# A change to a kernel

A Trainium2 kernel in Tile. Each change is traced through the code before it is run; then its result is given, and at the end why.

## The inputs

From the reference program:

~~~python
D_MODEL = 1024
BATCH = 1
SEQ = 256
DEPTH = 1
MEM_LEN = 256
POOL_WIDTH = D_MODEL // 2
POOL_WINDOWS = (2, 4, 8, 16)
POOL_GROUP = POOL_WIDTH // len(POOL_WINDOWS)
ATTN_WIDTH = D_MODEL - POOL_WIDTH
ATTN_HEAD_DIM = 64
ATTN_HEADS = ATTN_WIDTH // ATTN_HEAD_DIM
IN_WIDTH = POOL_WIDTH + 3 * ATTN_WIDTH
MOBA_BLOCK = 256
MOBA_TOPK = 3
Q_CHUNK = 16
XATTN_HEADS = 4
XATTN_HEAD_DIM = D_MODEL // XATTN_HEADS
D_FF = -(-8 * D_MODEL // (3 * 256)) * 256
DEEPNORM_ALPHA = (2.0 * DEPTH) ** 0.25
DEEPNORM_BETA = (8.0 * DEPTH) ** -0.25
LN_EPS = 1e-5
kernel_name = "hymba_pool_moba_deepnorm_layer"
_drawn_inputs = setup_inputs
def setup_inputs(seed: int = 0) -> dict:
    key = jax.random.key(seed)
    ks = jax.random.split(key, 20)
    f32 = jnp.float32
    nrm = lambda k, shape, s: jax.random.normal(k, shape, f32) * s
    L, D = DEPTH, D_MODEL
    return {
        "x": nrm(ks[0], (BATCH, SEQ, D), 1.0),
        "mem": nrm(ks[1], (BATCH, MEM_LEN, D), 1.0),
        "w_in": nrm(ks[2], (L, D, IN_WIDTH), D ** -0.5),
        "w_pool": nrm(ks[3], (L, len(POOL_WINDOWS), POOL_GROUP, POOL_GROUP), POOL_GROUP ** -0.5),
        "pool_scale": 1.0 + nrm(ks[4], (L, POOL_WIDTH), 0.02),
        "w_out": nrm(ks[5], (L, D, D), D ** -0.5 * DEEPNORM_BETA),
        "ln1_g": 1.0 + nrm(ks[6], (L, D), 0.02),
        "ln1_b": nrm(ks[7], (L, D), 0.02),
        "w_xq": nrm(ks[8], (L, D, D), D ** -0.5),
        "w_xkv": nrm(ks[9], (L, D, 2 * D), D ** -0.5),
        "w_xo": nrm(ks[10], (L, D, D), D ** -0.5 * DEEPNORM_BETA),
        "ln2_g": 1.0 + nrm(ks[11], (L, D), 0.02),
        "ln2_b": nrm(ks[12], (L, D), 0.02),
        "w_gate": nrm(ks[13], (L, D, D_FF), D ** -0.5),
        "w_up": nrm(ks[14], (L, D, D_FF), D ** -0.5),
        "w_down": nrm(ks[15], (L, D_FF, D), D_FF ** -0.5 * DEEPNORM_BETA),
        "ln3_g": 1.0 + nrm(ks[16], (L, D), 0.02),
        "ln3_b": nrm(ks[17], (L, D), 0.02),
    }
def setup_inputs(seed=0):
    import zlib
    import numpy as np
    out = dict(_drawn_inputs(seed))
    spreads = {}
    factors = {'pool_scale': 8.0,
     'ln1_b': 2.761,
     'ln2_g': 2.728,
     'ln2_b': 2.769,
     'ln3_g': 2.861,
     'ln3_b': 2.874}
    for name, (base, spread) in spreads.items():
        noise = np.random.default_rng([zlib.crc32(name.encode()), seed]).standard_normal(out[name].shape)
        drawn = base * np.exp(spread * noise) if base else spread * noise
        out[name] = __import__('jax').numpy.asarray(drawn.astype(out[name].dtype))
    for name, factor in factors.items():
        out[name] = (out[name] * factor).astype(out[name].dtype)
    return out
~~~

## The kernel

This version passes the check below. Parts that the changes do not touch are left out, as marked.

~~~python
# ... lines 1 to 4 stand in the diff
from concourse.masks import make_identity
from concourse._compat import with_exitstack
F32 = mybir.dt.float32
F32R = mybir.dt.float32r
AF = mybir.ActivationFunctionType
OP = mybir.AluOpType
AX = mybir.AxisListType
P = 128
D = 1024
S = 256
T = S // P
KD = D // P
CW = 256
# ... lines 18 to 21 left out
NFC = DFF // CW
WINDOWS = (2, 4, 8, 16)
PADW = 16
ALPHA = 2.0 ** 0.25
EPS = 1e-5
NEG = -3.0e38
RAW_BUFS, W_BUFS, LATE_BUFS = 7, 8, 1
A8_BUFS = 11
# ... lines 30 to 35 stand in the diff
LAST = DOWN[-2:]
ALL = slice(None)
CUT = 640
def r32(t):
    return t.bitcast(F32)
class Stream:
    def __init__(self, nc, raw_pool, pool):
        self.nc, self.raw_pool, self.pool = nc, raw_pool, pool
        self.fourth, self.held_raw = {}, {}
        self.src, self.raws, self.tiles, self.homes = [], [], [], []
        self.loads, self.splits = {}, {}
        self.used, self.held = 0, True
        self.pace, self.asked = 1, 0
        self.cuts, self.casts = {}, {}
        self.late, self.ahead = None, W_BUFS
    def add(self, src, parts=2):
        n = src.shape[1] // parts
        first = len(self.src)
        self.src += [src[:, i * n:(i + 1) * n, :] for i in range(parts)]
        return range(first, len(self.src))
    def add_fourth(self, src, of):
        number = len(self.src)
        self.src.append(src)
        self.fourth[number] = of
        self.held_raw[of] = number
        return number
    def before(self, number, load):
        self.loads.setdefault(number, []).append(load)
# ... lines 64 to 74 left out
                raw = self.raw_pool.tile(self.shape(i), F32, tag="raw", name=f"w{i}r")
# ... lines 76 to 86 left out
        self.late, self.ahead = (len(self.tiles), pool), W_BUFS + LATE_BUFS + 1
    def fetch_ahead(self):
        while len(self.raws) < len(self.src):
            i, done = len(self.raws), len(self.tiles)
            waiting = [j for j in range(len(self.homes), i)
# ... lines 92 to 95 left out
    def prepare(self, upto, eng=None):
        nc = self.nc
        while len(self.tiles) < min(upto, len(self.src)):
            i = len(self.tiles)
            src = self.src[i]
            for split in self.splits.pop(i, []):
                split()
            self.fetch(i + 1, nc.sync)
            raw = self.raws[i]
            shape = self.shape(i)
            pool = self.pool
            tags = [{"tag": "hi"}, {"tag": "lo"}]
            if self.late and (i - self.late[0]) % self.ahead < LATE_BUFS:
                pool = self.late[1]
            elif self.late and (i - self.late[0]) % self.ahead == LATE_BUFS:
                pool, tags = self.spare, [{"tag": "pair", "bufs": 3}] * 2
            hi = pool.tile(shape, F32R, name=f"w{i}h", **tags[0])
            lo = pool.tile(shape, F32R, name=f"w{i}l", **tags[1])
            for group in self.casts.get(i, [[slice(None)]]):
                for s in group:
                    nc.scalar.copy(hi[:, :, s], raw[:, :, s])
                if i + 1 in self.fourth:
                    self.fetch(i + 2, nc.sync)
                    nxt = self.raws[i + 1]
                    nc.vector.tensor_add(nxt[:, 0], self.raws[self.fourth[i + 1]][:, 0], nxt[:, 1])
                s = slice(group[0].start, group[-1].stop)
                (eng or nc.vector).tensor_sub(lo[:, :, s], raw[:, :, s], r32(hi[:, :, s]))
            self.tiles.append((hi, lo))
            self.fetch_ahead()
# ... lines 125 to 127 left out
    def get(self, numbers, k):
        n = self.src[numbers[0]].shape[1]
        self.prepare(numbers[k // n] + 1)
        self.asked += 1
        if not self.held and self.asked % self.pace == 0:
            self.prepare(min(self.used + self.ahead, len(self.tiles) + 1))
        return self.parts_of(numbers, k)
    def parts_of(self, numbers, k):
        n = self.src[numbers[0]].shape[1]
        hi, lo = self.tiles[numbers[k // n]]
        return hi[:, k % n, :], lo[:, k % n, :]
    def rows(self, numbers):
        return sum(self.src[i].shape[1] for i in numbers)
    def done(self, numbers, k):
        n = self.src[numbers[0]].shape[1]
        if k % n == n - 1:
            self.used += 1
# ... lines 145 to 151 stand in the diff
    dram = ctx.enter_context(tc.tile_pool(name="dram", bufs=1, space=bass.MemoryType.DRAM))
    rp = ctx.enter_context(tc.tile_pool(name="raw", bufs=RAW_BUFS, side="right"))
    wp = ctx.enter_context(tc.tile_pool(name="weights", bufs=W_BUFS))
    ap = ctx.enter_context(tc.tile_pool(name="acts", bufs=A8_BUFS))
    sp = ctx.enter_context(tc.tile_pool(name="small", bufs=3))
    pa = ctx.enter_context(tc.tile_pool(name="pacc", bufs=4, space=bass.MemoryType.PSUM))
    pb = ctx.enter_context(tc.tile_pool(name="pmisc", bufs=4, space=bass.MemoryType.PSUM))
    ctx.enter_context(tc.manual_schedule())
    early = ctx.enter_context(ExitStack())
    ep = early.enter_context(tc.tile_pool(name="early", bufs=1))
    def a8(name, dt=F32):
        return ap.tile([P, KD, S], dt, tag="a8", name=name)
    def bank(name):
        return pb.tile([P, 512], F32, tag="b", name=name)
    def accbank(name):
        return pa.tile([P, 512], F32, tag="acc", name=name)
    ws = Stream(nc, rp, wp)
    ws.spare = sp
    def cols(w, c):
        return ws.add(w[c])
    def rows(w, k0, c0, nk=1, width=D):
        return ws.add(w[k0 * P:(k0 + nk) * P, c0:c0 + width].rearrange("(k p) n -> p k n", p=P), 1)
# ... lines 174 to 183 left out
    c_v = [ws.add(block(w_qkv, (KD + i) * P * 1024, (2, 512)), 1) for i in range(KD // 2)]
    ws.cuts[0] = [(slice(0, 256), nc.scalar), (slice(256, 512), nc.scalar)]
    ws.casts[0] = [[slice(0, 128), slice(128, 256)], [slice(256, 512)]]
    c_u = [cols(w_u, c) for c in range(2)]
    c_xk = [cols(w_xk, c) for c in range(4)]
    mix_z = dram.tile([P, 2, len(MIXED), 512], F32, name="mix_z")
    mix_w = dram.tile([P, len(MIXED), 512], F32, name="mix_w")
    c_mix = [{}, {}]
    for j in range(len(MIXED)):
        c_mix[j]["y"] = ws.add(w_mix[:, 0:2, j, :], 1)[0]
        c_mix[j]["z"] = ws.add(mix_z[:, :, j, :], 1)[0]
    c_mix[0]["o"] = ws.add(w_mix[:, 3, :, :], 1)[0]
    for j in range(len(MIXED)):
        c_mix[j]["w"] = ws.add_fourth(mix_w[:, j:j + 1, :], c_mix[j]["y"])
# ... lines 198 to 204 stand in the diff
    c_dn = {}
    for j, c in enumerate(SUMMED):
        add = {"y": lambda: ws.add(w_sum[:, 0:2, j, :], 1)[0],
               "o": lambda: ws.add(w_sum[:, 3, j:min(j + 2, len(SUMMED)), :], 1)[0],
               "w": lambda: ws.add_fourth(sum_w[:, j:j + 1, :], c_dn[c]["y"]),
               "z": lambda: ws.add(sum_z[:, :, j, :], 1)[0]}
        c_dn[c] = {}
        for what in "ozyw" if c == SUMMED[-1] else "yowz" if j % 2 == 0 else "ywz":
            c_dn[c][what] = add[what]()
    for c in LAST:
        c_dn[c] = [ws.add(w_down[k * P:(k + 1) * P, :].rearrange("(k p) n -> p k n", p=P), 1)[0]
                   for k in (2 * c, 2 * c + 1)]
    xt = ap.tile([P, T, D], F32, tag="a8", name="xt")
    class Both:
        def __init__(self, name):
            self.tiles = [ap.tile([P, KD // 2, 2, S], F32R, tag="a8", name=f"{name}{i}") for i in range(2)]
        def parts(self, k, n, ts=ALL):
            t, j = self.tiles[k // 4], k % 4
            return t[:, j:j + n, 0, ts], t[:, j:j + n, 1, ts]
        def pair(self, k, ts=ALL):
            t, j = self.tiles[k // 4], k % 4
            return t[:, j, 0, ts], t[:, j, 1, ts]
        def both(self, k):
# ... lines 228 to 234 stand in the diff
    ws.homes += [home[1][:, 0:1, :], home[1][:, 1:2, :], home[1][:, 2:4, :]]
    def load_xt(k, n=2):
        nc.sync.dma_start(xr[:, k:k + n, :], block(x_t, k * P * S, (n, S)))
# ... lines 238 to 246 stand in the diff
    psc = pool_w[:, 4 * P:]
    def load_pool():
        nc.sync.dma_start(pool_w, w_pool)
    gb, gbs = {}, {}
    def load_norm(tag, i, v):
        def load():
            if i not in gbs:
                gbs[i] = ap.tile([P, 2, D], F32, tag="a8", name=f"gb{i}")
# ... lines 255 to 261 stand in the diff
        nc.sync.dma_start(mix_z, w_mix[:, 1:3])
        nc.sync.dma_start(mix_w, w_mix[:, 1])
    def load_first():
        gbs[1] = ap.tile([P, 2, D], F32, tag="a8", name="gb1")
# ... lines 266 to 274 stand in the diff
    def begin_sums(i):
        js = slice(i * THIRD, (i + 1) * THIRD)
        nc.sync.dma_start(sum_z[:, :, js], w_sum[:, 1:3, js])
    def begin_second(i):
        js = slice(i * THIRD, (i + 1) * THIRD)
        nc.sync.dma_start(sum_w[:, js], w_sum[:, 1, js])
    for i, c in enumerate((1, 2, 8)):
        ws.before(c_gu[c][0], lambda i=i: begin_sums(i))
        ws.before(c_gu[c][2], lambda i=i: begin_second(i))
    def add_to(dst, src):
        nc.gpsimd.dma_start(dst, src, accum_op=OP.add, max_dma_last_dim=8192)
    def add_quarters(i):
        js = slice(i * THIRD, (i + 1) * THIRD)
        add_to(sum_z[:, :, js], w_sum[:, 2:4, js])
        add_to(sum_w[:, js], sum_z[:, 1, js])
    ident = cp.tile([P, P], F32, name="ident")
# ... lines 291 to 307 left out
    def three(ps, w, y, start, stop, part=False):
        (wa, wb), (ya, yb) = w, y
        nc.tensor.matmul(ps, wa, ya, start=start, stop=False, skip_group_check=part)
        nc.tensor.matmul(ps, wa, yb, start=False, stop=False, skip_group_check=part)
        nc.tensor.matmul(ps, wb, ya, start=False, stop=stop, skip_group_check=part)
    def pair(hl, *ix):
        return hl[0][ix], hl[1][ix]
    def proj_both(pss, numbers, yT, group=KD):
        for k0 in range(0, KD, group):
            for k in range(k0, k0 + group):
                hi, _ = ws.get(numbers, k)
# ... lines 319 to 322 left out
            for k in range(k0, k0 + group):
                _, lo = ws.parts_of(numbers, k)
# ... lines 325 to 331 left out
    def proj_n(pss, numbers, yT, last=True):
# ... lines 333 to 338 left out
    def proj_rows(acc, chunks, get, pieces, first, last, free, again=False):
        last_k = sum(ws.rows(numbers) for numbers in chunks) - 1
        k0 = 0
        for numbers in chunks:
            nk = ws.rows(numbers)
            for t in sorted({piece[0] for piece in pieces}):
                for j in range(nk):
                    k = k0 + j
                    y = pair(get(k), ALL, slice(t * P, (t + 1) * P))
                    hi, lo = ws.get(numbers, j)
                    for piece in pieces:
                        if piece[0] == t:
                            s = slice(*piece[1:])
                            three(acc[piece], y, (hi[:, s], lo[:, s]), first and k == 0, last and k == last_k,
                                  again)
                    if free and t == pieces[-1][0]:
                        ws.done(numbers, j)
                    yield
            k0 += nk
    def run(gen, n=None):
        while n is None or n > 0:
            if next(gen, gen) is gen:
                return False
            n = None if n is None else n - 1
        return True
    def split(h, l, ps):
        nc.scalar.copy(h, ps)
        nc.vector.tensor_sub(l, ps, r32(h))
    def split_scaled(h, l, ps, scale):
        nc.scalar.mul(h, ps, scale)
        nc.vector.scalar_tensor_tensor(l, ps, scale, r32(h), op0=OP.mult, op1=OP.subtract)
    def transpose_tok(dst, tok, t, k0):
        ps = bank("tp")
        for k in range(4):
# ... lines 373 to 378 stand in the diff
        ps = bank("busy")
        spark = nc.const_aps.tensor(0.0, [P, P], F32)
        for _ in range(n):
            nc.tensor.matmul(ps[:, :P], spark, spark, start=True, stop=True)
    qk = [(accbank if i < 4 else bank)(f"pqk{i}") for i in range(8)]
    def keep_qk(i):
        dst, ps = qkT[:, i, :], qk[i]
        if i < 4:
            nc.scalar.mul(dst, ps[:, S:], HD ** -0.5)
            nc.vector.scalar_tensor_tensor(dst, ps[:, :S], HD ** -0.5, dst, op0=OP.mult, op1=OP.add)
        else:
            nc.scalar.copy(dst, ps[:, S:])
            nc.vector.tensor_add(dst, ps[:, :S], dst)
    def product_qk(k):
        x_hi, x_lo = xT.pair(k)
        first, last = k == 0, k == KD - 1
# ... lines 395 to 431 left out
        ws.before_split(c_qk[k][0], lambda k=k: split_xt(k))
# ... lines 433 to 449 left out
    ws.held = False
    for k in range(KD):
        ws.held = k >= 6
        product_qk(k)
    ws.held = False
    def exps(dst, src, mx, sign=1.0):
        sm = sp.tile([P, 2], F32, name="sm", bufs=6)
        for j in range(2):
            nc.scalar.activation(dst[:, j, :], src[:, j, :], AF.Exp, bias=mx[:, j:j + 1], scale=sign,
                                 accum_out=sm[:, j:j + 1])
        return sm
    def scaled(dst, sm):
        nc.vector.reciprocal(sm, sm)
        for j in range(2):
            nc.vector.tensor_scalar(dst[:, j, :], dst[:, j, :], sm[:, j:j + 1], None, op0=OP.mult)
    def negmax(src):
        mx = sp.tile([P, 2], F32, name="mx", bufs=6)
        nc.vector.tensor_reduce(mx, src, op=OP.max, axis=AX.X, negate=True)
        return mx
    probs = {}
    def scores(hq, t):
# ... lines 471 to 479 left out
        for j in range(2):
            pr = sp.tile([P, 2, S], F32, name="pr", bufs=PR_BUFS)[:, :, :w]
# ... lines 482 to 487 left out
        for pr, sm in todo:
            scaled(pr, sm)
    cT = ap.tile([P, 2, 4, S], F32R, tag="a8", name="cT")
    forms = ap.tile([P, len(MIXED), 8, P], F32, tag="a8", name="forms")
    pts, mixed = {}, {}
# ... lines 493 to 497 left out
    def add_forms(q, eng=nc.vector):
        eng.tensor_sub(q[..., 4:6, :], q[..., 0:2, :], q[..., 1:4:2, :])
        eng.tensor_sub(q[..., 6, :], q[..., 5, :], q[..., 0, :])
        eng.tensor_add(q[..., 7, :], q[..., 2, :], q[..., 6, :])
    def mix_forms(i):
        t = ap.tile([P, 2, 8, P], F32R, tag="a8", name=f"mix{i}")
        mixed[i] = t[:, 0], t[:, 1]
# ... lines 505 to 519 left out
    def attend(hp):
        s0, s1 = pts[hp]
        po = bank("po")
# ... lines 523 to 527 left out
        hi, lo = home_of(4 + hp)
# ... lines 529 to 545 left out
    def mix_pool(g):
        pm = bank("pm")
        nc.tensor.matmul(pm[:, :S], pool_w[:, g * P:(g + 1) * P], upad[:, g, PADW:], start=True, stop=True)
        hi, lo = home_of(g)
# ... lines 550 to 553 left out
    def do_v():
        pieces = [(t, 0, 512) for t in range(T)]
        acc = {piece: accbank("pv") for piece in pieces}
        yield from proj_rows(acc, c_v, xT.pair, pieces, True, True, True)
        for piece in pieces:
# ... lines 559 to 572 left out
        for f, ps in enumerate(pss):
            nc.scalar.copy(hi[:, f], ps[:, :S])
        for f, ps in enumerate(pss):
            nc.vector.tensor_sub(left[:, f], ps[:, :S], r32(hi[:, f]))
        for f, ps in enumerate(pss):
            nc.vector.tensor_add(lo[:, f], ps[:, S:], left[:, f])
    def do_xk():
        for c in range(4):
            pss = [accbank("pxk") for _ in range(2)]
            yield from proj_both(pss, c_xk[c], mT, KD if c else 4)
            left = sp.tile([P, 2, S], F32, name="xkl", tag="pr", bufs=PR_BUFS)
            split_both(*[y[:, 2 * c:2 * c + 2, :] for y in xkT], left, pss)
    v, u, xk = do_v(), do_u(), do_xk()
    ws.pace = 3
# ... lines 587 to 607 left out
    ws.held = True
# ... lines 609 to 611 left out
    ws.held = False
# ... lines 613 to 619 left out
    ws.pace = 2
# ... lines 621 to 626 left out
    for i in range(len(MIXED)):
        mix_forms(i)
    run(xk)
    ws.pace = 1
    early.close()
    late = ctx.enter_context(tc.tile_pool(name="late", bufs=LATE_BUFS))
    rows_of = {}
# ... lines 634 to 640 stand in the diff
            self.st = sp.tile([P, 4, 6], F32, name="st")
            self.n = 0
        def add(self, c0, c1, acc):
            self.sum(c0, c1, acc)
            self.measure(c0, c1)
        def sum(self, c0, c1, acc):
            s = slice(c0, c1)
            nc.vector.scalar_tensor_tensor(self.r[:, s], self.tok[:, s], ALPHA, acc, op0=OP.mult, op1=OP.add)
        def measure(self, c0, c1, src=None):
            nc.vector.bn_stats(self.st[:, self.n, :], self.r[:, c0:c1] if src is None else src)
            if self.n == 0:
                squares = self.st[:, 0, 2:3]
                nc.vector.tensor_scalar(squares, squares, EPS * D, None, op0=OP.add)
            self.n += 1
        def stats(self):
            self.mv = sp.tile([P, 2], F32, name="mv")
            nc.vector.bn_aggr(self.mv, self.st[:, :self.n, :])
            self.rs = sp.tile([P, 1], F32, name="rs")
            nc.gpsimd.tensor_tensor(self.rs, self.mv[:, 1:2], mhalf, op=OP.pow)
        def centre(self, c0, c1, src=None):
            s = slice(c0, c1)
            r = self.r[:, s]
            nc.vector.scalar_tensor_tensor(r, r if src is None else src, self.mv[:, 0:1], gb["g", self.i][:, s],
                                           op0=OP.subtract, op1=OP.mult)
        def scale(self, c0, c1):
            s = slice(c0, c1)
            nc.vector.scalar_tensor_tensor(self.dst[:, s], self.r[:, s], self.rs, gb["b", self.i][:, s],
                                           op0=OP.mult, op1=OP.add)
        def scale_rows(self, c0, c1):
            s = slice(c0, c1)
            nc.scalar.activation(self.dst[:, s], self.r[:, s], AF.Copy, bias=0.0, scale=self.rs)
# ... lines 672 to 677 stand in the diff
                self.centre(*half)
            for half in HALVES:
# ... lines 680 to 701 stand in the diff
                return got
    h1 = ap.tile([P, T, D], F32, tag="a8", name="h1")
# ... lines 704 to 719 stand in the diff
            ws.next()
    class Shared:
        def __init__(self, norms, m):
            self.norms, self.m = norms, m
            self.sums = [sp.tile([P, 512], F32, name=name, tag="pr", bufs=PR_BUFS) for name in ("m1", "u2", "u3")]
        def residual(self, t, half, y):
            norm, s = self.norms[t], slice(*half)
            nc.vector.scalar_tensor_tensor(norm.r[:, s], norm.tok[:, s], ALPHA, y, op0=OP.mult, op1=OP.add)
        def combine(self, *rows):
            m, (m1, u2, u3) = self.m, self.sums
            lower, upper = HALVES
            if 0 in rows:
                nc.scalar.copy(m1, m[1])
                self.residual(0, lower, m[1])
                nc.vector.tensor_add(u2, m[6], m1)
                self.residual(0, upper, m[5])
            if 1 in rows:
                nc.vector.tensor_add(u3, m[7], u2)
                self.residual(1, upper, m[5])
            for t in rows:
                r = self.norms[t].r[:, slice(*upper)]
                nc.vector.tensor_sub(r, r, (u2, u3)[t])
            if 1 in rows:
# ... lines 743 to 759 stand in the diff
        shared.combine(t)
        for half in HALVES:
            add(norm, *half, until(mix)[1])
            norm.measure(*half)
        if t == 0:
            norm.stats()
            for half in HALVES:
                norm.centre(*half)
# ... lines 768 to 773 stand in the diff
        ws.next()
    norm.finish()
    h1T = Both("h1T")
    xv = [ap.tile([P, T, D], F32R, tag="a8", name=f"xv{i}") for i in range(2)]
    def do_xv():
        acc = {piece: accbank("xv") for piece in PIECES}
        yield from proj_rows(acc, c_xv, mT.pair,
                             PIECES, True, True, True)
        for t, c0, c1 in PIECES:
            split(xv[0][:, t, c0:c1], xv[1][:, t, c0:c1], acc[t, c0, c1])
    gv = do_xv()
    run(gv, 8)
    for t in range(T):
        for k0 in (0, 4):
# ... lines 788 to 794 stand in the diff
        yield from proj_both(pss, c_xq[h], h1T)
        xqT[h] = hi, lo = [sp.tile([P, 2, S], F32R, name=f"xq{i}", tag="pr", bufs=PR_BUFS) for i in range(2)]
        left = sp.tile([P, 2, S], F32, name="xql", tag="pr", bufs=PR_BUFS)
        for f, ps in enumerate(pss):
            nc.scalar.mul(hi[:, f], ps[:, :S], 256 ** -0.5)
            nc.vector.scalar_tensor_tensor(left[:, f], ps[:, :S], 256 ** -0.5, r32(hi[:, f]),
# ... lines 801 to 808 stand in the diff
        for n, (t, kk, q, k) in enumerate(order):
# ... lines 810 to 832 stand in the diff
    xscores(0)
    run(xq[1])
    run(xq[2], 3)
    xprobs_t(0)
# ... lines 837 to 878 stand in the diff
        if c in SUMMED:
            t = (late if c == 8 else ap).tile([P, 2, 8, P], F32R, tag="a8", name=f"g{c}")
            gT[c] = t[:, 0], t[:, 1]
            return
        if not shared:
            shared.append(ap.tile([P, 2, 8, P], F32R, tag="a8", name="go"))
        j = LAST.index(c)
        gT[c] = tuple(shared[0][:, n, 4 * j:4 * j + 4] for n in range(2))
    def gated_pair(c, k, t):
        return pair(gT[c], ALL, 2 * k + t)
    sg0 = sp.tile([P, T, CW], F32, name="sg", tag="pr", bufs=PR_BUFS)
    def gated_row(t, ps):
        sg = sg0[:, t, :]
        nc.scalar.activation(sg, ps[:, :CW], AF.Silu, bias=0.0, scale=1.0)
# ... lines 893 to 900 left out
    class Gated:
        def __init__(self, c, pss):
            self.c, self.pss = c, pss
            self.forms = sp.tile([P, 8, P], F32, name="sq", tag="pair", bufs=3)
            gate = self.forms[:, 0:4].rearrange("p (f t) s -> p f (t s)", f=2)
            self.sums = [gate, sp.tile([P, 2, S], F32, name="sg", tag="pr", bufs=PR_BUFS)]
        def add(self):
            for i, y in enumerate(self.sums):
                for f in range(2):
                    ps = self.pss[2 * i + f]
                    nc.scalar.copy(y[:, f, :], ps[:, S:])
                    nc.vector.tensor_add(y[:, f, :], ps[:, :S], y[:, f, :])
        def multiply(self):
            gate, up = self.sums
            nc.scalar.activation(gate, gate, AF.Silu, bias=0.0, scale=1.0)
            nc.vector.tensor_mul(gate, gate, up)
        def split(self):
            gated_parts(self.c)
            hi, lo = gT[self.c]
            q, n = self.forms, 4
            if self.c in SUMMED:
                n = 8
                add_forms(q)
            split(hi[:, :n], lo[:, :n], q[:, :n])
# ... lines 925 to 938 stand in the diff
            ws.widen(late)
            for i in range(2):
                add_quarters(i)
        if c == 7:
            add_quarters(2)
        gu = proj_both(pss, c_gu[c], h2T, KD if c < NFC - 3 else 4)
        run(gu, 2)
        if left:
            left.multiply()
# ... lines 948 to 953 stand in the diff
        if c == NFC - 1:
            run(gu, 7)
            ws.held = True
        run(gu)
        left = Gated(c, pss)
        left.add()
    ws.held = False
    ws.next()
    def store(t, y, c0, c1, queue=nc.sync):
        queue.dma_start(out[t * P:(t + 1) * P, c0:c1], y[:, c0:c1])
    m = {n: accbank(f"m{n}") for n in (1, 2, 3, 5)}
    m |= {n: bank(f"m{n}") for n in (7, 6, 4, 0)}
# ... lines 966 to 969 left out
    def summed(c):
# ... lines 971 to 976 left out
        for what in order:
            number = c_dn[c][what]
# ... lines 979 to 985 left out
    QUARTERS = {2: (0, 0, 512), 3: (0, 512, D), 4: (1, 0, 512), 0: (1, 512, D)}
    def pieces():
        for group in (((2, 0, 512),), ((3, 0, 512),), ((4, 0, 512),), ((0, 0, 256),), ((0, 256, 512),)):
            n, c0, c1 = group[0]
# ... lines 990 to 992 left out
            for c in LAST:
                for k, number in enumerate(c_dn[c]):
                    ws.prepare(number + 1)
                    for n, c0, c1 in group:
                        t, first, _ = QUARTERS[n]
# ... lines 998 to 1014 left out
    norms = [Norm(3, t, h2[:, t, :]) for t in range(T)]
    Shared(norms, m).combine(0, 1)
    rest = [sp.tile([P, CW], F32R, name=f"rest{i}", tag="pr", bufs=PR_BUFS) for i in range(2)]
    nc.scalar.copy(rest[0], norms[1].r[:, 768:])
    dn = pieces()
    norm = norms[0]
    for half in HALVES:
# ... lines 1022 to 1025 left out
    for half in HALVES:
        norm.centre(*half)
    for half in HALVES:
# ... lines 1029 to 1031 left out
    norm = norms[1]
# ... lines 1033 to 1036 left out
    acc = until(dn)
    norm.measure(768, D, acc)
    norm.stats()
    norm.centre(768, D, acc)
    norm.centre(CUT, 768)
    norm.centre(0, CUT)
    diag = sp.tile([P, P], F32, name="diag", tag="pr", bufs=PR_BUFS)
    nc.scalar.activation(diag, ident, AF.Copy, bias=0.0, scale=norm.rs)
    ps = bank("end")[:, :D - CUT]
    nc.tensor.matmul(ps, ident, gb["b", 3][:, CUT:], start=True, stop=False)
    nc.tensor.matmul(ps, diag, norm.r[:, CUT:], start=False, stop=True)
    norm.scale(0, 512)
    store(1, norm.r, 0, 512)
    nc.scalar.copy(norm.r[:, CUT:], ps)
    store(1, norm.r, CUT, D, nc.scalar)
    norm.scale(512, CUT)
# ... lines 1053 to 1059 stand in the diff
    from concourse.bass_utils import run_bass_kernel_spmd
    nc = bacc.Bacc("TRN2", target_bir_lowering=False, num_devices=1, dynamic_dma_scratch_size=1024)
    arrays, args = {}, []
    given = {name: np.asarray(a).reshape(np.shape(a)[1:]) for name, a in inputs.items()}
    def transposed(a):
        return a.reshape(S, KD, P).transpose(2, 1, 0)
    def chunks(w):
        return w.reshape(KD, P, -1, CW).transpose(2, 1, 0, 3)
    given["w_pool"] = np.concatenate([given["w_pool"].transpose(1, 0, 2).reshape(P, 4 * P),
                                      given["pool_scale"].reshape(4, P).T], axis=1)
    def blocks(a, groups):
        a = a.reshape(-1, P, a.shape[1])
# ... lines 1072 to 1077 stand in the diff
    given["w_qkv"] = np.concatenate([first.ravel(), w_in[3 * P:, 512:1536].ravel(), blocks(w_in[:, 1536:], pairs)])
    given["w_u"], given["w_xk"] = chunks(given["w_in"][:, :512]), chunks(given["w_xkv"][:, :D])
    given["w_xq"] = chunks(given["w_xq"])
    given["w_gu"] = np.concatenate([chunks(given["w_gate"]), chunks(given["w_up"])], axis=3)
    def quarters(w, which):
# ... lines 1083 to 1088 stand in the diff
        args.append(nc.dram_tensor(f"in_{name}", a.shape, mybir.dt.from_np(a.dtype), kind="ExternalInput").ap())
    args.append(nc.dram_tensor("out_0", (S, D), F32, kind="ExternalOutput").ap())
    with tile.TileContext(nc) as tc:
        decoder_layer(tc, *args)
    r = run_bass_kernel_spmd(nc, [arrays], core_ids=[0])
    return r.results[0]["out_0"].reshape(1, S, D)
~~~

## The check

Each version is built for the chip and then run in the instruction-level simulator with its race detector on. The run must end, and the outputs must be finite and agree with the reference within bounds. A version can fail by a data race, a semaphore race, a deadlock, NaN or inf, wrong values, a read of memory that it has not written, or a refusal by the build. The simulator fills memory that was never written with NaN and refuses most reads of bytes that still belong to an earlier tile. Tile gives a tile its slot at its first write; tiles of one tag take their slots in the order in which the code first writes them, while other ready work may be reordered; a deadlock over slots is found when the kernel is built.

## Change 1, to the kernel above

~~~diff
--- before.py
+++ after.py
@@ -1,4 +1,5 @@
 from contextlib import ExitStack
+from itertools import chain
 import concourse.bass as bass
 import concourse.tile as tile
 from concourse import mybir
@@ -30,6 +31,7 @@
 PR_BUFS = 6
 BUSY = 7
 MIXED = (2, 0)
+CROSSED = (0, 1)
 SINGLE = (2, 3, 6, 7)
 DOWN = (1, 2, 3, 4, 5, 6, 7, 8, 10, 0, 9)
 SUMMED = DOWN[:-2]
@@ -145,7 +147,7 @@
 @with_exitstack
 def decoder_layer(
     ctx: ExitStack, tc: tile.TileContext, x, x_t, mem_t, w_qkv, w_u, w_pool, w_out,
-    w_mix, ln1, w_xq, w_xk, w_xkv, w_xo, ln2_g, ln2_b, w_gu, w_down, w_sum, ln3_g, ln3_b, out,
+    w_mix, ln1, w_xq, w_xk, w_xkv, w_xo, w_xs, ln2, ln2_t, w_gu, w_down, w_sum, ln3_g, ln3_b, out,
 ):
     nc = tc.nc
     cp = ctx.enter_context(tc.tile_pool(name="const", bufs=1))
@@ -198,7 +200,16 @@
     c_one = [rows(w_out, k, 0) for k in SINGLE]
     c_xv = [rows(w_xkv, k, D) for k in range(KD)]
     c_xq = [cols(w_xq, c) for c in range(4)]
-    c_xo = [rows(w_xo, k, 0) for k in range(KD)]
+    xo_z = dram.tile([P, 2, len(CROSSED), 512], F32, name="xo_z")
+    xo_w = dram.tile([P, len(CROSSED), 512], F32, name="xo_w")
+    c_xo = [{}, {}]
+    for j in range(len(CROSSED)):
+        c_xo[j]["y"] = ws.add(w_xs[:, 0:2, j, :], 1)[0]
+        c_xo[j]["z"] = ws.add(xo_z[:, :, j, :], 1)[0]
+    c_xo[0]["o"] = ws.add(w_xs[:, 3, :, :], 1)[0]
+    for j in range(len(CROSSED)):
+        c_xo[j]["w"] = ws.add_fourth(xo_w[:, j:j + 1, :], c_xo[j]["y"])
+    c_xone = [rows(w_xo, k, 0) for k in range(2 * len(CROSSED), KD)]
     c_gu = [ws.add(w_gu[c], 4) for c in range(NFC)]
     sum_z = dram.tile([P, 2, len(SUMMED), 512], F32, name="sum_z")
     sum_w = dram.tile([P, len(SUMMED), 512], F32, name="sum_w")
@@ -228,7 +239,8 @@
             return self.tiles[k // 4][:, k % 4].rearrange("p a s -> p (a s)")
     xT, mT = Both("xT"), Both("mT")
     def load_x():
-        nc.sync.dma_start(xt, x.rearrange("(t p) d -> p t d", p=P))
+        for t in range(T):
+            nc.sync.dma_start(xt[:, t, :], x[t * P:(t + 1) * P, :])
     xr = a8("xr")
     home = [ap.tile([P, 4, 512], F32, tag="a8", name=f"wr{i}") for i in range(2)]
     ws.homes = [home[0][:, n:n + 1, :] for n in range(4)]
@@ -238,9 +250,11 @@
     def split_xt(k, n=2):
         split(*xT.parts(k, n), xr[:, k:k + n, :])
     mr = []
-    def load_mem():
-        mr.append(a8("mr"))
-        nc.sync.dma_start(mr[0], mem_t)
+    def load_mem(i):
+        if not mr:
+            mr.append(a8("mr"))
+        ks = slice(4 * i, 4 * i + 4)
+        nc.sync.dma_start(mr[0][:, ks, :], mem_t[:, ks, :])
     def split_mem(k):
         split(*mT.parts(k, 4), mr[0][:, k:k + 4, :])
     pool_w = ep.tile([P, 4 * P + 4], F32, name="pool_w")
@@ -255,7 +269,8 @@
             gb[tag, i] = gbs[i][:, "gb".index(tag), :]
             nc.sync.dma_start(gb[tag, i], v[None, :].to_broadcast([P, D]))
         return load
-    ws.before(c_v[3][0], load_mem)
+    for i in range(2):
+        ws.before(c_v[3][0], lambda i=i: load_mem(i))
     ws.before(c_xk[1][0], load_pool)
     ws.before(c_mix[0]["y"], load_x)
     def begin_mix():
@@ -266,9 +281,19 @@
         nc.sync.dma_start(gbs[1], ln1[None, :, :].to_broadcast([P, 2, D]))
         gb["g", 1], gb["b", 1] = (gbs[1][:, i, :] for i in range(2))
     ws.before(c_xk[1][1], begin_mix)
+    def begin_cross():
+        for j in range(len(CROSSED)):
+            nc.sync.dma_start(xo_z[:, :, j, :], w_xs[:, 1:3, j, :])
+        nc.sync.dma_start(xo_w, w_xs[:, 1])
+    turned = cp.tile([P, 2, KD], F32, name="turned")
+    def load_second():
+        gbs[2] = ap.tile([P, 2, D], F32, tag="a8", name="gb2")
+        nc.sync.dma_start(gbs[2], ln2[None, :, :].to_broadcast([P, 2, D]))
+        gb["g", 2], gb["b", 2] = (gbs[2][:, i, :] for i in range(2))
     ws.before(c_one[0][0], load_first)
-    ws.before(c_xq[2][0], load_norm("g", 2, ln2_g))
-    ws.before(c_xo[0][0], load_norm("b", 2, ln2_b))
+    ws.before(c_one[1][0], begin_cross)
+    ws.before(c_xq[1][0], lambda: nc.sync.dma_start(turned, ln2_t))
+    ws.before(c_gu[0][3], load_second)
     ws.before(c_dn[5]["y"], load_norm("g", 3, ln3_g))
     ws.before(c_dn[5]["w"], load_norm("b", 3, ln3_b))
     THIRD = len(SUMMED) // 3
@@ -373,6 +398,15 @@
             nc.tensor.transpose(ps[:, k * P:(k + 1) * P], tok[:, (k0 + k) * P:(k0 + k + 1) * P], ident)
         ts = slice(t * P, (t + 1) * P)
         split(*dst.parts(k0, 4, ts), ps.rearrange("p (k t) -> p k t", k=4))
+    def transpose_unit(dst, tok, t, k0):
+        ps = bank("tp")
+        for k in range(4):
+            nc.tensor.transpose(ps[:, k * P:(k + 1) * P], tok[:, (k0 + k) * P:(k0 + k + 1) * P], ident)
+        y = sp.tile([P, 4, P], F32, name="turn", tag="pr", bufs=PR_BUFS)
+        for k in range(4):
+            nc.scalar.activation(y[:, k, :], ps[:, k * P:(k + 1) * P], AF.Identity,
+                                 bias=turned[:, 1, k0 + k:k0 + k + 1], scale=turned[:, 0, k0 + k:k0 + k + 1])
+        split(*dst.parts(k0, 4, slice(t * P, (t + 1) * P)), y)
     qkT = a8("qkT")
     qT, kT = qkT[:, 0:4, :], qkT[:, 4:8, :]
     def keep_busy(n):
@@ -634,7 +668,7 @@
     class Norm:
         def __init__(self, i, t, tok, dst=None):
             self.i, self.tok = i, tok
-            if t == 0:
+            if i not in rows_of:
                 rows_of[i] = ap.tile([P, T, D], F32, tag="a8", name=f"r{i}")
             self.r = rows_of[i][:, t, :]
             self.dst = self.r if dst is None else dst
@@ -672,6 +706,19 @@
         def add_bias(self, c0, c1):
             s = slice(c0, c1)
             nc.gpsimd.tensor_add(self.dst[:, s], self.dst[:, s], gb["b", self.i][:, s])
+        def unit(self):
+            shift = sp.tile([P, 1], F32, name="shift")
+            nc.vector.scalar_tensor_tensor(shift, self.mv[:, 0:1], -1.0, self.rs, op0=OP.mult, op1=OP.mult)
+            for c0, c1 in HALVES:
+                s = slice(c0, c1)
+                nc.scalar.activation(self.r[:, s], self.r[:, s], AF.Identity, bias=shift, scale=self.rs)
+        def vectors(self):
+            for c0, c1 in HALVES:
+                s = slice(c0, c1)
+                nc.vector.tensor_mul(self.r[:, s], self.r[:, s], gb["g", self.i][:, s])
+                yield
+                nc.vector.tensor_add(self.r[:, s], self.r[:, s], gb["b", self.i][:, s])
+                yield
         def finish(self):
             self.stats()
             for half in HALVES:
@@ -680,22 +727,6 @@
                 self.scale(*half)
     HALVES = ((0, 512), (512, D))
     PIECES = tuple((t, *half) for t in range(T) for half in HALVES)
-    def project(chunks, get, held, homes, pieces=PIECES):
-        acc = {piece: home("acc") for piece, home in zip(PIECES, homes)}
-        if pieces != PIECES:
-            (*_, (_, _, c), _), last = pieces, PIECES[-1]
-            acc[pieces[-2]], acc[pieces[-1]] = acc[last][:, :c - last[1]], bank("acc")[:, :last[2] - c]
-        head, rest = chunks[:-held], chunks[-held:]
-        done = sum(ws.rows(numbers) for numbers in head)
-        if head:
-            yield from proj_rows(acc, head, get, PIECES, True, pieces != PIECES, True)
-        ws.prepare(ws.used + ws.ahead)
-        ws.prepare(ws.used + ws.ahead, nc.gpsimd)
-        ws.held = True
-        for piece in pieces:
-            yield from proj_rows(acc, rest, lambda k: get(done + k), [piece], not head or piece[1] % 512 != 0, True,
-                                 piece == pieces[-1], bool(head) and pieces != PIECES)
-            yield piece, acc[last] if pieces != PIECES and piece == pieces[-2] else acc[piece]
     def until(gen):
         for got in gen:
             if got is not None:
@@ -704,16 +735,14 @@
     PLAN = {"y": ((0, 2, 2), (1, 3, 7)), "z": ((1, 5, 5), (0, 7, 4)), "w": ((0, 4, 3), (1, 6, 6))}
     mm = {n: accbank(f"m{n}") for n in (2, 3, 1, 6)}
     mm |= {n: bank(f"m{n}") for n in (5, 7, 4, 0)}
-    def mix_pairs():
-        def product(what, c, half, of, n, form):
-            number = c_mix[c][what]
-            ws.prepare(number + 1)
-            hi, lo = ws.tiles[number]
-            three(mm[n], pair(mixed[of], ALL, form), (hi[:, half], lo[:, half]), of == 0, True, True)
+    def seven(m, numbers, forms):
         for what, j in (("y", 0), ("z", 0), ("y", 1), ("z", 1), ("o", 0), ("w", 0), ("w", 1)):
             for half, of, n, form in ([(0, 0, 1, 0), (1, 1, 1, 0)] if what == "o" else
                                       [(half, j, n, form) for half, n, form in PLAN[what]]):
-                product(what, j, half, of, n, form)
+                number = numbers[j][what]
+                ws.prepare(number + 1)
+                hi, lo = ws.tiles[number]
+                three(m[n], pair(forms[of], ALL, form), (hi[:, half], lo[:, half]), of == 0, True, True)
                 ws.next()
                 yield
             ws.used += 1
@@ -743,17 +772,15 @@
                 self.residual(1, lower, u3)
     def add(norm, c0, c1, acc):
         nc.vector.tensor_add(norm.r[:, c0:c1], acc, norm.r[:, c0:c1])
-    def mix_ones():
+    def ones(m, numbers, get):
         ws.prepare(ws.used + ws.ahead)
-        ws.prepare(ws.used + ws.ahead, nc.gpsimd)
         ws.held = True
         for piece, n in zip(PIECES, (2, 3, 4, 0)):
-            yield from proj_rows({piece: mm[n]}, c_one, lambda k: (cT[:, 0, k], cT[:, 1, k]), [piece], n == 0, True,
-                                 piece == PIECES[-1], True)
-            yield piece, mm[n]
-    run(mix_pairs())
+            yield from proj_rows({piece: m[n]}, numbers, get, [piece], n == 0, True, piece == PIECES[-1], True)
+            yield piece, m[n]
+    run(seven(mm, c_mix, mixed))
     norms = [Norm(1, t, xt[:, t, :], h1[:, t, :]) for t in range(T)]
-    mix = mix_ones()
+    mix = ones(mm, c_one, lambda k: (cT[:, 0, k], cT[:, 1, k]))
     run(mix, 1)
     shared = Shared(norms, mm)
     for t, norm in enumerate(norms):
@@ -768,6 +795,8 @@
             for half in HALVES:
                 norm.scale_rows(*half)
             norm.add_bias(0, D)
+            add_to(xo_z, w_xs[:, 2:4])
+            add_to(xo_w, xo_z[:, 1])
     run(mix)
     ws.held = False
     for _ in range(2):
@@ -788,7 +817,7 @@
             transpose_tok(h1T, h1[:, t, :], t, k0)
             run(gv, 2)
     run(gv)
-    oT = (a8("oTh", F32R), a8("oTl", F32R))
+    crossed, others = {}, ap.tile([P, 2, 4, S], F32R, tag="a8", name="others")
     xqT, xpr, xpt = {}, {}, {}
     def do_xq(h):
         pss = [(bank if h == 0 else accbank)("pxq") for _ in range(2)]
@@ -801,8 +830,8 @@
                                            op0=OP.mult, op1=OP.subtract)
             nc.vector.scalar_tensor_tensor(lo[:, f], ps[:, S:], 256 ** -0.5, left[:, f],
                                            op0=OP.mult, op1=OP.add)
-    def xscores(h):
-        ps = bank("xs").rearrange("p (t s) -> p t s", t=2)
+    def xscores(h, home=None):
+        ps = (home or bank("xs")).rearrange("p (t s) -> p t s", t=2)
         q_hi, q_lo = xqT[h]
         order = [(t, kk, q_hi, k) for t in range(T) for kk in range(2) for k in xkT]
         order += [(t, kk, q_lo, xkT[0]) for t in range(T) for kk in range(2)]
@@ -810,23 +839,35 @@
             nc.tensor.matmul(ps[:, t, :], q[:, kk, t * P:(t + 1) * P], k[:, 2 * h + kk], start=n == 0,
                              stop=q is q_lo and kk == 1, skip_group_check=True)
         pr = sp.tile([P, 2, S], F32, name="xpr", tag="pr", bufs=PR_BUFS)
-        scaled(pr, exps(pr, ps, negmax(ps)))
+        sm = exps(pr, ps, negmax(ps))
+        nc.vector.reciprocal(sm, sm)
+        for t in range(T):
+            nc.scalar.activation(pr[:, t, :], pr[:, t, :], AF.Copy, bias=0.0, scale=sm[:, t:t + 1])
         xpr[h] = pr
-    def xprobs_t(h):
-        pp = bank("xpt").rearrange("p (s t) -> p s t", s=2)
+    def xprobs_t(h, home=None):
+        pp = (home or bank("xpt")).rearrange("p (s t) -> p s t", s=2)
         for s in range(2):
             for t in range(T):
                 nc.tensor.transpose(pp[:, s, t * P:(t + 1) * P], xpr[h][:, t, s * P:(s + 1) * P], ident)
         st = sp.tile([P, 2, 2, S], F32R, name="xst", tag="pair", bufs=3)
         xpt[h] = st[:, 0], st[:, 1]
         split(*xpt[h], pp)
-    def xattend(h):
-        po = bank("xo").rearrange("p (d t) -> p d t", d=2)
+    def xattend(h, home=None):
+        po = (home or bank("xo")).rearrange("p (d t) -> p d t", d=2)
         for dd in range(2):
             for s in range(2):
                 c = h * 256 + dd * P
                 three(po[:, dd, :], pair(xv, ALL, s, slice(c, c + P)), pair(xpt[h], ALL, s), s == 0, s == 1)
-        split(oT[0][:, 2 * h:2 * h + 2, :], oT[1][:, 2 * h:2 * h + 2, :], po)
+        if h in CROSSED:
+            q = sp.tile([P, 8, P], F32, name="xforms", tag="pair", bufs=3)
+            nc.scalar.copy(q[:, 0:4].rearrange("p (d t) s -> p d (t s)", d=2), po)
+            add_forms(q)
+            t = ap.tile([P, 2, 8, P], F32R, tag="a8", name=f"cross{h}")
+            crossed[h] = t[:, 0], t[:, 1]
+            split(*crossed[h], q)
+            return
+        j = 2 * (h - len(CROSSED))
+        split(others[:, 0, j:j + 2, :], others[:, 1, j:j + 2, :], po)
     xq = [do_xq(h) for h in range(XH)]
     run(xq[0])
     run(xq[1], 7)
@@ -837,42 +878,54 @@
     run(xq[2], 4)
     xscores(1)
     run(xq[2])
+    xattend(0)
     run(xq[3], 3)
     xprobs_t(1)
     run(xq[3], 4)
     xscores(2)
-    xattend(0)
+    run(xq[3], 5)
+    xattend(1)
     run(xq[3])
+    homes = [bank(f"x{i}") for i in range(4)]
+    xm = {n: accbank(f"x{n}") for n in (2, 3, 5, 7)} | {1: homes[3], 4: homes[2], 6: homes[0], 0: homes[1]}
+    xo = seven(xm, c_xo, crossed)
+    xprobs_t(2, homes[0])
+    run(xo, 2)
+    xscores(3, homes[1])
+    run(xo, 2)
+    xattend(2, homes[2])
+    run(xo, 4)
+    xprobs_t(3, homes[0])
+    run(xo, 2)
+    xattend(3, homes[1])
+    run(xo)
     h2T = Both("h2T")
-    h2 = ap.tile([P, T, D], F32, tag="a8", name="h2")
-    xo = project(c_xo, lambda k: (oT[0][:, k], oT[1][:, k]), 4, (accbank,) * 4)
-    xattend(1)
+    h2 = ap.tile([P, T, D], F32, tag="a8", name="r2")
+    rows_of[2] = h2
+    norms = [Norm(2, t, h1[:, t, :]) for t in range(T)]
+    xo = ones(xm, c_xone, lambda k: (others[:, 0, k], others[:, 1, k]))
     run(xo, 1)
-    xprobs_t(2)
-    run(xo, 2)
-    xscores(3)
-    xattend(2)
-    run(xo, 3)
-    xprobs_t(3)
-    run(xo, 2)
-    xattend(3)
-    norm = Norm(2, 0, h1[:, 0, :], h2[:, 0, :])
+    Shared(norms, xm).combine(0, 1)
+    norm = norms[0]
     for half in HALVES:
-        norm.add(*half, until(xo)[1])
-    norm.finish()
-    norm = Norm(2, 1, h1[:, 1, :], h2[:, 1, :])
+        add(norm, *half, until(xo)[1])
+        norm.measure(*half)
+    norm.stats()
+    norm.unit()
+    norm = norms[1]
     acc0 = until(xo)[1]
     warm = sp.tile([P, 40], F32, name="warm", bufs=1)[:, 0:1]
     nc.scalar.activation(warm, mhalf, AF.Silu, bias=0.0, scale=1.0)
-    run(xo, 3)
-    norm.add(*HALVES[0], acc0)
-    transpose_tok(h2T, h2[:, 0, :], 0, 0)
-    norm.add(*HALVES[1], until(xo)[1])
+    run(xo, 1)
+    add(norm, *HALVES[0], acc0)
+    norm.measure(*HALVES[0])
+    transpose_unit(h2T, h2[:, 0, :], 0, 0)
+    run(xo, 2)
+    transpose_unit(h2T, h2[:, 0, :], 0, 4)
+    add(norm, *HALVES[1], until(xo)[1])
+    norm.measure(*HALVES[1])
     norm.stats()
-    transpose_tok(h2T, h2[:, 0, :], 0, 4)
-    for half in HALVES:
-        norm.centre(*half)
-        norm.scale(*half)
+    norm.unit()
     run(xo)
     gT, shared = {}, []
     def gated_parts(c):
@@ -925,14 +978,14 @@
     first = [bank("pg") for t in range(T)]
     gu0 = proj_n({0: first[0]}, c_gu[0], h2T, False)
     run(gu0, 7)
-    transpose_tok(h2T, h2[:, 1, :], 1, 0)
+    transpose_unit(h2T, h2[:, 1, :], 1, 0)
     run(gu0)
     gated_row(0, first[0])
-    transpose_tok(h2T, h2[:, 1, :], 1, 4)
+    transpose_unit(h2T, h2[:, 1, :], 1, 4)
     ws.held = False
     run(proj_n({1: first[1]}, c_gu[0], h2T))
     gated_row(1, first[1])
-    left = None
+    left, later = None, chain(*(norm.vectors() for norm in norms))
     for c in range(1, NFC):
         pss = [(accbank if c % 2 else bank)("pg") for _ in range(4)]
         if c == 3:
@@ -948,6 +1001,7 @@
         run(gu, 2)
         if left:
             left.split()
+            run(later, 1)
         else:
             run(gu, 4)
             gated_t()
@@ -1053,7 +1107,7 @@
     store(1, norm.r, 512, CUT)
     run(dn)
 _INS = ["x", "x_t", "mem_t", "w_qkv", "w_u", "w_pool", "w_out", "w_mix", "ln1", "w_xq", "w_xk",
-        "w_xkv", "w_xo", "ln2_g", "ln2_b", "w_gu", "w_down", "w_sum", "ln3_g", "ln3_b"]
+        "w_xkv", "w_xo", "w_xs", "ln2", "ln2_t", "w_gu", "w_down", "w_sum", "ln3_g", "ln3_b"]
 def kernel(**inputs):
     import numpy as np
     import concourse.bacc as bacc
@@ -1072,6 +1126,8 @@
         return np.concatenate([a[g].transpose(1, 0, 2).ravel() for g in groups])
     w_in, pairs = given["w_in"], [[k, k + 1] for k in range(0, KD, 2)]
     given["ln1"] = np.stack([given["ln1_g"], given["ln1_b"]])
+    given["ln2"] = np.stack([given["ln2_g"], given["ln2_b"]])
+    given["ln2_t"] = given["ln2"].reshape(2, KD, P).transpose(2, 0, 1)
     given["x_t"] = blocks(given["x"].T, [[0], [1]] + pairs[1:])
     given["mem_t"] = transposed(given["mem"])
     first = w_in[:3 * P, 512:1536].reshape(3, P, 2, 512).transpose(0, 2, 1, 3)
@@ -1083,6 +1139,7 @@
         w = w.reshape(-1, 2, P, 2, 512)[list(which)]
         return np.stack([w[:, i, :, j].transpose(1, 0, 2) for i, j in ((1, 0), (1, 1), (0, 1), (0, 0))], axis=1)
     given["w_sum"], given["w_mix"] = quarters(given["w_down"], SUMMED), quarters(given["w_out"], MIXED)
+    given["w_xs"] = quarters(given["w_xo"], CROSSED)
     for name in _INS:
         a = np.ascontiguousarray(given[name])
         arrays[f"in_{name}"] = a
~~~

### Trace

1. Hunks in order.
 - Imports and `CROSSED = (0, 1)`. New inputs `w_xs`, `ln2`, `ln2_t`.
 - DRAM tiles `xo_z` and `xo_w`; stream entries `c_xo` (y, z, y, z, o, w, w) and `c_xone` (rows 4 to 7).
 - `load_x` and `load_mem` split into two DMAs each.
 - `begin_cross`, `turned` (const pool) and `load_second` (`gb2`, tag a8, before `c_gu[0][3]`).
 - `transpose_unit`: bank, tag "pr", `turned`.
 - `Norm`: rows are reused when `i in rows_of`; `unit` and `vectors` are new; `project` is removed.
 - `seven` and `ones` are generalised; two accumulating DMAs are added after row 0 of norm 1.
 - Cross attention: `others`, `cross0`, `cross1` (a8), `xforms` (pair), optional PSUM homes, and an `xm` of eight banks.
 - Norm 2 works in `r2`, which is also `h2`; `later` is stepped once per gate chunk.
 - Host: `ln2`, `ln2_t`, `w_xs`.

2. Do the split loads cover all bytes? `load_x` writes `xt[:, 0, :]` and `xt[:, 1, :]` from rows 0 to 127 and 128 to 255. `load_mem` writes `ks` 0 to 3 and 4 to 7, and creates the tile once. Both are complete.

3. Are the DRAM sums right? `begin_cross` copies w1, w2 into `xo_z` and w1 into `xo_w`. `add_to(xo_z, w_xs[:, 2:4])` gives w1+w2, w2+w3; then `add_to(xo_w, xo_z[:, 1])` gives w1+w2+w3. The second accumulate reads what the first wrote. The Trainium skill says only the completion semaphore orders two DMAs; Tile generates that wait from the tracked write. The stream's fourth form adds w0. This matches the arithmetic of `add_quarters`.

4. Do indices agree? `quarters(w_xo, (0, 1))` takes rows 0 to 255 and 256 to 511, which are heads 0 and 1 at head width 256. `xforms` rows are d0t0, d0t1, d1t0, d1t1, the same order as in `Gated`. `others` holds heads 2 and 3 at j = 0 and 2, and `c_xone` is rows 4 to 7. `ones` reads `others[:, 0, k]` for k = 0 to 3. Agreement holds.

5. Do the PSUM homes collide? `seven` gives 14 yields, two per entry. First two: n=2, 3; then `xscores(3, homes[1])`; next two: n=5, 7; then `xattend(2, homes[2])`; four more: 2, 3, 5, 7; then `xprobs_t(3, homes[0])`; o into n=1, `homes[3]`; then `xattend(3, homes[1])`. Last four: 4 (`homes[2]`), 6 (`homes[0]`), after those temporaries have been read. n=0 (`homes[1]`) starts in `ones`. Each reuse is through the same tile, so its dependencies are tracked. First writes run homes 0, 1, 2, 3, as created.

6. Can `transpose_unit` get a bank while four homes live? `combine(0, 1)` makes the last reads of m[1] and m[6], emitted before it, so two slots of tag "b" are free. Allocation is from a free pool, which closes this.

7. Is `transpose_unit` right, and before the in-place edit? `unit` leaves (r − mean)·rs in `h2`; the activation applies `turned[:, 0]` as scale and `turned[:, 1]` as bias per feature, [P, 1] operands, legal on ScalarE. `ln2_t` is (2, KD, P) transposed to [P, 2, KD], matching the tile. All four transposes are emitted before any `vectors` step. `vectors` multiplies by g and then adds b, so `h2` is complete once eight steps have run.

8. How many steps does `later` get, and when? DFF is 2816, so NFC = 11. The loop `for c in range(1, NFC)` has `left` None at c=1; `run(later, 1)` runs at c=2 to 10, nine times for eight steps. Step 1 is at c=2, step 7 at c=8, step 8 at c=9. Step 8 is the second-half `tensor_add` of norm 1, reading `gb["b", 2]`. The values get finished; but `gb2` now stays live until the iteration c=9.

9. Do eleven a8 slots hold that? At 8 KiB each, in the gate phase:
 - `h2T`: two tiles, read by `proj_both(pss, c_gu[c], h2T, ...)` through c=10.
 - `h2`: one, kept as `tok` of norm 3.
 - `go`: one, shared by chunks 0 and 9; chunk 0 belongs to LAST, and its first half is made at c=1 by `gated_t`, whose body is left out.
 - `g1`, `g2`, ...: one per chunk in SUMMED, except 8, which goes to `late`; all are kept for the down projection.
 - `gb2`: one, until step 8.

10. Run by hand. At c=2, `left.split()` writes `g1`: 2+1+1+1 plus `gb2` is 6. At c=5, `g4` makes 9. At c=7, `g6` makes 2+1+1+6+1 = 11, exactly full. At c=8, `left` is `Gated(7)`; 7 is in SUMMED and is not 8, so `ap.tile(..., name=f"g{c}")` needs a twelfth slot.

11. Can one of the eleven be released first? `h2T` is read by products of c=8, 9 and 10. `run(gu, 2)` of c=8 precedes the split, but the rest follows, and c=9 follows still later. `h2` and `g1` to `g6` are needed after the loop. `go` receives chunk 9 later. `gb2` needs step 8, at c=9. So nothing frees before `g7` is first written.

12. Could step 8 run ahead of it? The kernel is under `tc.manual_schedule()`. `split` issues the ScalarE copy into `hi` of `g7`, the first write, then a VectorE subtraction reading that `hi`. Step 7 and step 8 are VectorE instructions emitted after that subtraction, and the Trainium skill says VectorE's queue is strict FIFO. Copy waits for slot, slot waits for step 8, step 8 waits behind the subtraction, the subtraction waits for the copy. The cycle is closed.

13. Check against the version before. There `load_norm` also filled one `gb2` tile, but its last read was the norm's `scale`, before the gate loop. At c=8 it then held 2+1+1+7 = 11, which agrees with `A8_BUFS = 11` and explains `late` for chunk 8. The new lifetime adds one to an exact fit.

14. Remaining: the cross tiles. With h1, xv (2), `h1T` (2), `others`, `cross0`, `cross1`, `r2` and `gb2`, earlier tiles die as their phases end; this peak is less certain, since the homes of `xkT` are left out. `xforms` uses the 4 KiB "pair" tag in turn with `xst`, each consumed before three more. No other fault appears.

15. Forecast: arithmetic and PSUM order hold, but the a8 tag is demanded twelve times at chunk 7's split while `gb2` waits for a later VectorE step. This follows on the emitted order, so the build should find a slot deadlock.

Verdict before the run: it deadlocks (chance of passing: 6 in 100).

### Result

The version deadlocked.

~~~text
DeadlockException: Deadlock detected!
Tile w114r_3050 (needed by I-3051, InstDMACopy from kernel.py::79) is waiting for a slot of tag 'raw' of pool 'raw' (bufs=7); all of that tag's slots are held by w107r_2856, w108r_2870, w109r_2884, w110r_2955, w111r_2969, w112r_2983, w113r_2997.
Tile g7_3031 (needed by I-3035, InstTensorCopy from kernel.py::390) is waiting for a slot of tag 'a8' of pool 'acts' (bufs=11); all of that tag's slots are held by g1_2345, g2_2472, g3_2584, g4_2696, g5_2807, g6_2920, gb2_1797, go_2254, h2T0_1969, h2T1_1970, r2_1971.
Tile pg_3233 (needed by I-3237, InstMatmult from kernel.py::345) is waiting for a slot of tag 'b' of pool 'pmisc' (bufs=4); all of that tag's slots are held by pg_3009, pg_3010, pg_3011, pg_3012.
If the tiles on a line above must be live at the same time, raise bufs= for their tag or give some of them another tag.
  line 1148, in kernel: with tile.TileContext(nc) as tc:
~~~

## Trying a fix

Trace steps 8 to 12 found this: `g7_3031` needs a twelfth `a8` slot while `gb2_1797` is one of eleven holders. The `raw` line for `w114r_3050` and the bank line for `pg_3233` likely only queue behind it. The eight `later` steps must end before chunk 7's split.

~~~diff
--- before.py
+++ after.py
@@ -1002,5 +1002,5 @@
         if left:
             left.split()
-            run(later, 1)
+            run(later, 2)
         else:
             run(gu, 4)
~~~

Two steps per chunk from c=2 end `later` at c=5, so `gb2` is released before `g7` is first written at c=8; then h2T 2, r2, go and g1 to g7 make exactly 11. The transposes of `h2` still precede every step, and the values stay the same. The remaining risk is a second fault, over slots or races, in the down projection or the new cross sums, which the deadlock could have hidden. Chance of passing: 84 in 100.

The patched version passed the check.

The run confirms that the a8 demand fits once `later` ends at c=5, and no second fault appeared; the patched version was not run on a chip. The patch cures the fault for the check and adds no ordering beyond the earlier emission. It gives up the spread of one `vectors` step per chunk, packing two into each of c=2 to 5. One alternative, untested, is to issue the remaining steps ahead of `left.split()` at c=8.

## Why change 1 failed

A tile keeps its slot until its last access has run, so under `tc.manual_schedule()` that access must not stand behind the instruction that waits for the slot. Before the change, the last read of `gb2` was in `norm.scale`, ahead of the gate loop.

On a chip. The build stops while the instructions are being ordered, so no program exists and nothing reaches a chip.

The trace in hindsight. Steps 10 to 12 decided it and hold: the eleven slots are full at c=7, chunk 7's tile is the twelfth at c=8, and step 8 of `later` is emitted only at c=9. Step 9 touched a left-out body, `gated_t`, but the message confirms that `go` is held. Step 14 left the `a8` peak of the cross-attention phase open, with the homes of `xkT` left out. The message shows `g1` to `g6` already holding slots, so the build had got past that phase, and the patched version passed the whole check.

To carry over. When a change spreads a tile's last reads over later loop passes, list that tag's live tiles pass by pass against `bufs`, and check whether the releasing read is queued behind the instruction that needs the slot.
